# A change to a kernel

A Trainium2 kernel in Tile for eight cores. Each change is traced through the code before it is run; then its result is given, and at the end why.

## The inputs

From the reference program:

~~~python
D_MODEL = 2048
BATCH = 1
SEQ = 256
DEPTH = 1
HEAD_DIM = 64
N_NSA_HEADS = D_MODEL // (2 * HEAD_DIM)
N_NSA_KV = N_NSA_HEADS // 4
NSA_HPG = N_NSA_HEADS // N_NSA_KV
N_SB_HEADS = D_MODEL // (4 * HEAD_DIM)
N_FOX_HEADS = D_MODEL // (4 * HEAD_DIM)
MIX_WIDTH = (N_NSA_HEADS + N_SB_HEADS + N_FOX_HEADS) * HEAD_DIM
CMP_LEN = 32
CMP_STRIDE = 16
SLC_LEN = 64
SLC_TOPK = 8
WINDOW = 512
Q_BLOCK = 128
N_GROUPS = 4
EXPERTS_PER_GROUP = 4
N_EXPERTS = N_GROUPS * EXPERTS_PER_GROUP
INNER_TOPK = 2
D_FF_EXPERT = D_MODEL // 8
ALPHA = (2 * DEPTH) ** 0.25
BETA_INIT = (8 * DEPTH) ** -0.25
EPS = 1e-5
NEG_BIG = -1e30
SEL_BONUS = 1e6
NSA_Q_W = N_NSA_HEADS * HEAD_DIM
NSA_KV_W = N_NSA_KV * HEAD_DIM
SB_W = N_SB_HEADS * HEAD_DIM
FOX_W = N_FOX_HEADS * HEAD_DIM
PROJ_SIZES = (NSA_Q_W, NSA_KV_W, NSA_KV_W, NSA_KV_W, NSA_KV_W, NSA_KV_W, NSA_KV_W, 3 * N_NSA_HEADS, SB_W, SB_W, SB_W, FOX_W, FOX_W, FOX_W, N_FOX_HEADS)
V_PARTS = (2, 4, 6, 10, 13)
F32 = jnp.float32
~~~

The reference program's inputs, by name, type and shape, before any split over the cores:

~~~text
x: bfloat16 [1, 256, 2048]
w_in: bfloat16 [1, 2048, 5688]
cmp_pos_k: bfloat16 [1, 32, 64]
cmp_w1_k: bfloat16 [1, 32, 64, 64]
cmp_w2_k: bfloat16 [1, 64, 64]
cmp_pos_v: bfloat16 [1, 32, 64]
cmp_w1_v: bfloat16 [1, 32, 64, 64]
cmp_w2_v: bfloat16 [1, 64, 64]
fox_forget_bias: bfloat16 [1, 8]
norm_nsa: bfloat16 [1, 1024]
norm_sb: bfloat16 [1, 512]
norm_fox: bfloat16 [1, 512]
w_out: bfloat16 [1, 2048, 2048]
ln1_g: bfloat16 [1, 2048]
ln1_b: bfloat16 [1, 2048]
router_group_w: bfloat16 [1, 2048, 4]
router_group_b: bfloat16 [1, 4]
router_expert_w: bfloat16 [1, 2048, 16]
router_expert_b: bfloat16 [1, 16]
expert_w_gate: bfloat16 [1, 16, 2048, 256]
expert_w_up: bfloat16 [1, 16, 2048, 256]
expert_w_down: bfloat16 [1, 16, 256, 2048]
ln2_g: bfloat16 [1, 2048]
ln2_b: bfloat16 [1, 2048]
~~~

## The kernel

This version passes the check below. Parts that the changes do not touch are left out, as marked.

~~~python
import contextlib
import numpy as np
import ml_dtypes
from concourse import mybir, bass
BF = mybir.dt.bfloat16
F32 = mybir.dt.float32
ACT = mybir.ActivationFunctionType
ALU = mybir.AluOpType
AX = mybir.AxisListType
GROUP = [list(range(8))]
ALPHA = 2.0 ** 0.25
EPS = 1e-5
NEG = -1e30
CORES = ("core_a", "core_b", "hbm")
C_NQ, C_CK, C_CV, C_SK, C_SV, C_WK, C_WV, C_NG = 0, 1024, 1280, 1536, 1792, 2048, 2304, 2560
C_SBQ, C_SBK, C_SBV, C_FQ, C_FK, C_FV, C_FF = 2608, 3120, 3632, 4144, 4656, 5168, 5680
def input_shard_spec():
    return {
        "w_out": (None, None, CORES),
        "fox_forget_bias": (None, CORES),
        "norm_sb": (None, CORES),
        "norm_fox": (None, CORES),
        "expert_w_gate": (None, CORES, None, None),
        "expert_w_up": (None, CORES, None, None),
        "expert_w_down": (None, None, None, CORES),
    }
def _consts():
    p = np.arange(128)
    ident = np.eye(128)
# ... lines 30 to 42 left out
    iota1 = np.tile(np.arange(1, 129)[None, :], (128, 1))
    cb = np.concatenate([ident, causal, strict_t, u, nl, cmask.reshape(128, 32), iota1, valid], axis=1)
# ... lines 45 to 60 left out
def kernel(tc, ins, outs):
# ... lines 62 to 64 left out
    e3_d = nc.inline_tensor(e3_np, name="e3")
    cb_d = nc.inline_tensor(cb_np, name="cb")
    sl_d = nc.inline_tensor(sl_np, name="slopes")
    own_d = nc.inline_tensor(own_np, name="ownm")
    V, S, T, G = nc.vector, nc.scalar, nc.tensor, nc.gpsimd
    D = nc.sync
# ... lines 71 to 76 left out
    with contextlib.ExitStack() as st:
        pool = st.enter_context(tc.sbuf_pool(name="sb", bufs=1))
        pp = st.enter_context(tc.psum_pool(name="ps", bufs=2))
        st.enter_context(tc.manual_schedule(engines={mybir.EngineType.PE, mybir.EngineType.DVE, mybir.EngineType.Activation, mybir.EngineType.Pool}))
        def sb(shape, dt, name, tag=None):
            return pool.tile(shape, dt, name=name, tag=tag or name)
        def ps(shape, dt, tag):
            return pp.tile(shape, dt, name=tag, tag=tag)
        xs = sb([128, 2, 2048], BF, "xs", "big0")
        cb = sb([128, cb_np.shape[1]], BF, "cb")
        x_v = x_d.rearrange("(t p) c -> p t c", p=128)
        D.dma_start(out=xs[:, :, 0:1024], in_=x_v[:, :, 0:1024])
        D.dma_start(out=cb[:], in_=cb_d[:, :])
        D.dma_start(out=xs[:, :, 1024:2048], in_=x_v[:, :, 1024:2048])
        ident = cb[:, 0:128]
        causal = cb[:, 128:256]
        strict_t = cb[:, 256:384]
        cmask = cb[:, 640:672]
        iota1 = cb[:, 672:800]
        ub = cb[:, 384:512]
        cf = sb([128, 384], F32, "cf")
        ones2 = sb([128, 256], F32, "ones2")
        onesb = sb([128, 128], BF, "onesb")
        zb = sb([128, 512], BF, "zb")
        V.memset(zb[:], 0.0)
        def warm(n, N=256):
            wt = ps([128, 512], F32, "pp")
            for _ in range(n):
                T.matmul(wt[:, 0:N], zb[:, 0:128], zb[:, 0:N], start=True, stop=True)
        warm(18)
        validf = sb([128, 2], F32, "validf")
        epst = sb([128, 1], F32, "epst")
        hTv = sb([64, 4, 32], BF, "hTv")
        G.memset(hTv[:], 0.0)
        vc = sb([128, 4, 64], BF, "vc")
        G.memset(vc[:], 0.0)
        pc = sb([128, 2, 4, 32], BF, "pc")
        G.memset(pc[:], 0.0)
        G.memset(ones2[:, 0:128], 1.0)
        G.memset(ones2[:, 128:256], -1.0)
        G.memset(onesb[:], 1.0 / 1024)
        G.memset(epst[:], EPS)
        G.tensor_copy(cf[:, 0:128], ident)
        G.tensor_copy(cf[:, 128:384], cb[:, 384:640])
        G.tensor_copy(validf[:], cb[:, 800:802])
        identf, f_u, f_nl = cf[:, 0:128], cf[:, 128:256], cf[:, 256:384]
        f_one, f_none = ones2[:, 0:128], ones2[:, 128:256]
        def wdma(t_ap, cols, off):
            D.dma_start(out=t_ap, in_=w_in[:, :, bass.ds(off, cols)])
        w_q = sb([128, 16, 256], BF, "w_q", "wq")
        wdma(w_q[:], 256, C_NQ + grp * 256)
        w_k = sb([128, 16, 64], BF, "w_k")
        wdma(w_k[:], 64, C_SK + par * 512 + grp * 64)
        qT = sb([67, 4, 256], BF, "qT")
        kT = sb([67, 256], BF, "kT")
        kcT = sb([67, 16], BF, "kcT")
        qF = sb([67, 256], BF, "qF")
        kF = sb([67, 256], BF, "kF")
        e3 = sb([67, 3], F32, "e3")
        G.memset(qF[64:67, :], 1.0)
        D.dma_start(out=qT[64:67].rearrange("p h t -> p (h t)"), in_=sl_d[bass.ds(pid, 1), :, :].rearrange("a r c -> (a r) c"))
        D.dma_start(out=kT[64:67, :], in_=aug_d[:, 0:256])
        D.dma_start(out=kcT[64:67, :], in_=aug_d[:, 256:272])
        D.dma_start(out=e3[64:67, :], in_=e3_d[:, :])
# ... lines 141 to 145 left out
        D.dma_start(out=fb[:], in_=ins["fox_forget_bias"][0].partition_broadcast(128))
        own = sb([128, 34], F32, "own")
        D.dma_start(out=own[:], in_=own_d[bass.ds(pid, 1), :].rearrange("a c -> (a c)").partition_broadcast(128))
        def wload2(off0, off1, name, tag):
            t = sb([128, 16, 128], BF, name, tag)
            wdma(t[:, :, 0:64], 64, off0)
            wdma(t[:, :, 64:128], 64, off1)
            return t
# ... lines 154 to 159 left out
        for i, s in enumerate("kv"):
            for half in range(2):
                D.dma_start(out=cw1[half * 64:half * 64 + 64, i, :, :],
                            in_=ins["cmp_w1_" + s][0, half * 16:half * 16 + 16].rearrange("l d e -> d l e"))
            D.dma_start(out=cw2[:, i, :], in_=ins["cmp_w2_" + s][0])
        w_sb = wload2(C_SBQ + pid * 64, C_SBK + pid * 64, "w_sb", "wt1")
# ... lines 166 to 170 left out
        D.dma_start(out=ngc[0:64, :], in_=ins["norm_sb"][0].rearrange("(p o) -> p o", o=1))
        D.dma_start(out=ngc[64:128, :], in_=ins["norm_fox"][0].rearrange("(p o) -> p o", o=1))
        ngr = sb([8, 128], BF, "ngr")
        D.dma_start(out=ngr[:], in_=ins["norm_nsa"][0].rearrange("(k p) -> k p", p=128))
        w_o = sb([128, 2, 8, 256], BF, "w_o")
        wo_d = ins["w_out"][0]
        D.dma_start(out=w_o[:, 0], in_=wo_d[0:1024].rearrange("(r p) c -> p r c", p=128))
        D.dma_start(out=w_o[0:64, 1], in_=wo_d[1024:1536].rearrange("(r p) c -> p r c", p=64))
        xo = sb([128, 2, 256], BF, "xo")
        D.dma_start(out=xo[:], in_=x_v[:, :, bass.ds(pid * 256, 256)])
        D.dma_start(out=w_o[64:128, 1], in_=wo_d[1536:2048].rearrange("(r p) c -> p r c", p=64))
        def gate_dma(t_ap, src_ap):
            G.tensor_copy(t_ap, src_ap)
        xT = sb([128, 16, 256], BF, "xT", "big1")
        for kq in range(4):
            pt = ps([128, 4, 256], BF, "pt")
            for j in range(4):
                k = kq * 4 + j
                for tt in range(2):
                    T.transpose(pt[:, j, tt * 128:(tt + 1) * 128], xs[:, tt, k * 128:(k + 1) * 128], ident)
            if kq % 2 == 0:
                V.tensor_copy(xT[:, kq * 4:kq * 4 + 4, :], pt[:])
            else:
                S.copy(xT[:, kq * 4:kq * 4 + 4, :], pt[:])
        def projT(w, M=128, c0=0):
            acc = ps([128, 256], F32, "pp")
            for k in range(16):
                T.matmul(acc[0:M, :], w[:, k, c0:c0 + M], xT[:, k, :], start=(k == 0), stop=(k == 15))
            return acc
        def qk_pair(w, qd, kd):
            a = projT(w)
            V.tensor_scalar(qd, a[0:64, :], 0.125, None, op0=ALU.mult)
            S.copy(kd, a[64:128, :])
        def projN(w, c0, N):
            acc = ps([128, 2, 256], F32, "pp")
            for tt in range(2):
                for k in range(16):
                    T.matmul(acc[:, tt, 0:N], xT[:, k, tt * 128:(tt + 1) * 128], w[:, k, c0:c0 + N], start=(k == 0), stop=(k == 15))
            return acc
        for i in range(2):
            a = projT(w_q, 128, i * 128)
            V.tensor_scalar(qT[0:64, 2 * i], a[0:64], 0.125, None, op0=ALU.mult)
            S.mul(qT[0:64, 2 * i + 1], a[64:128], 0.125)
        a = projT(w_k, 64)
        S.copy(kT[0:64], a[0:64])
        nm = sb([128, 2, 4], F32, "nm")
        rs = sb([128, 2, 4], F32, "rs")
        PTs = []
        def scores(pr):
            sA = ps([128, 2, 256], F32, "sc")
            sB = ps([128, 2, 128], F32, "sc")
            for h in range(2):
                hh = 2 * pr + h
                T.matmul(sA[:, h, :], qT[:, hh, 128:256], kT[:, :], start=True, stop=False)
                T.matmul(sA[:, h, 128:256], ident, causal, start=False, stop=True)
            for h in range(2):
                hh = 2 * pr + h
                T.matmul(sB[:, h, :], qT[:, hh, 0:128], kT[:, 0:128], start=True, stop=False)
                T.matmul(sB[:, h, :], ident, causal, start=False, stop=True)
            P = sb([128, 6, 128], BF, f"P{pr}")
            V.reduce_max(nm[:, 1, 2 * pr:2 * pr + 2], sA[:], axis=AX.X, negate=True)
            V.reduce_max(nm[:, 0, 2 * pr:2 * pr + 2], sB[:], axis=AX.X, negate=True)
            for h in range(2):
                hh = 2 * pr + h
                S.activation(P[:, 2 + 2 * h:4 + 2 * h, :].rearrange("p a b -> p (a b)"), sA[:, h, :], ACT.Exp, bias=nm[:, 1, hh:hh + 1], accum_out=rs[:, 1, hh:hh + 1])
            for h in range(2):
                hh = 2 * pr + h
                S.activation(P[:, h, :], sB[:, h, :], ACT.Exp, bias=nm[:, 0, hh:hh + 1], accum_out=rs[:, 0, hh:hh + 1])
            return P
        def ptrans(pr, P):
            ptp = ps([128, 6, 128], BF, "pt")
            for i in range(6):
                T.transpose(ptp[:, i, :], P[:, i, :], ident)
            PT = sb([128, 6, 128], BF, f"PT{pr}")
            V.tensor_copy(PT[:, 0:3], ptp[:, 0:3])
            S.copy(PT[:, 3:6], ptp[:, 3:6])
            return PT
        def pv(PT):
            po = ps([128, 2, 2, 64], F32, "po")
            for h in range(2):
                T.matmul(po[:, 0, h, :], PT[:, h, :], v1[:, 0, :], start=True, stop=True)
            for h in range(2):
                T.matmul(po[:, 1, h, :], PT[:, 2 + 2 * h, :], v1[:, 0, :], start=True, stop=False)
                T.matmul(po[:, 1, h, :], PT[:, 3 + 2 * h, :], v1[:, 1, :], start=False, stop=True)
            return po
        a = projN(w_v1, 0, 77)
        P0 = scores(0)
# ... lines 258 to 262 left out
        V.tensor_copy(v1[:], a[:, :, 0:64])
        S.activation(gt[:], a[:, :, 64:76], ACT.Exp, scale=-1.0)
        V.tensor_tensor(fz[:], a[:, :, 76], fb[:].to_broadcast([128, 2]), op=ALU.add)
        S.activation(fa[:], fz[:], ACT.Abs)
        S.activation(fa[:], fa[:], ACT.Exp, scale=-1.0)
        S.activation(fa[:], fa[:], ACT.Ln, bias=1.0)
        V.tensor_scalar(gt[:], gt[:], 1.0, None, op0=ALU.add)
        V.reciprocal(gt[:], gt[:])
        V.tensor_scalar(fz[:], fz[:], -1.0, 0.0, op0=ALU.mult, op1=ALU.max)
        V.tensor_tensor(nlf[:], fz[:], fa[:], op=ALU.add)
        posT = sb([128, 32], F32, "posT")
        pst = ps([128, 32], BF, "pt")
        T.transpose(pst[:], posr[:].rearrange("l i d -> l (i d)"), ident[0:32, 0:32])
        V.tensor_copy(posT[:], pst[:])
# ... lines 277 to 279 left out
        P1 = scores(1)
# ... lines 281 to 285 left out
        cps = ps([67, 256], F32, "po")
# ... lines 287 to 300 left out
        G.tensor_scalar(c1[r3, 2], cbh[r3, 2], e3[r3, 2:3], None, op0=ALU.mult)
        G.tensor_tensor(c1[r3, 0], c1[r3, 0], c1[r3, 1], op=ALU.add)
        G.tensor_tensor(kF[r3], c1[r3, 0], c1[r3, 2], op=ALU.add)
        warm(8)
        PTs.append(ptrans(0, P0))
        hps = ps([64, 2, 16], F32, "po")
        for i in range(2):
            for l in range(16):
# ... lines 309 to 313 left out
        V.tensor_tensor(hg[:], hx[:], hx[:], op=ALU.mult)
        V.tensor_scalar(hg[:], hg[:], 0.044715, 1.0, op0=ALU.mult, op1=ALU.add)
        V.tensor_tensor(hg[:], hg[:], hx[:], op=ALU.mult)
        S.activation(hg[:], hg[:], ACT.Exp, scale=-2.0 * 0.7978845608028654)
        gtv = gt[:].rearrange("p t (h j) -> p t h j", j=3)
        gsel = sb([128, 2, 4], F32, "gsel")
        gsl2 = sb([128, 2, 4], F32, "gsl2")
        V.tensor_scalar(gsel[:], gtv[:, :, :, 1], own[:, 32:33], None, op0=ALU.mult)
        V.tensor_scalar(gsl2[:], gtv[:, :, :, 2], own[:, 33:34], None, op0=ALU.mult)
        V.tensor_tensor(gsel[:], gsel[:], gsl2[:], op=ALU.add)
        V.tensor_scalar(hg[:], hg[:], 1.0, None, op0=ALU.add)
        V.reciprocal(hg[:], hg[:])
        V.tensor_tensor(hT[:], hg[:, 0], hx[:, 0], op=ALU.mult)
        V.tensor_tensor(hTv[:, :, 0:15], hg[:, 1].unsqueeze(1).to_broadcast([64, 4, 15]), hx[:, 1].unsqueeze(1).to_broadcast([64, 4, 15]), op=ALU.mult)
        PTs.append(ptrans(1, P1))
        V.reciprocal(rs[:], rs[:])
        V.tensor_tensor(rs[:], rs[:], gsel[:], op=ALU.mult)
        qS = sb([64, 256], BF, "qS")
        kS = sb([64, 256], BF, "kS")
        qk_pair(w_sb, qS[:], kS[:])
        kps = ps([64, 16], F32, "po")
        vps = ps([128, 64], F32, "po")
        T.matmul(kps[:, 0:15], cw2[:, 0, :], hT[:], start=True, stop=True)
        T.matmul(vps[:], hTv[:].rearrange("p h n -> p (h n)"), cw2[:, 1, :], start=True, stop=True)
        V.tensor_copy(kcT[0:64, 0:15], kps[:, 0:15])
        for h in range(4):
            hp = slice(32 * h, 32 * h + 32)
            (V.tensor_copy if h % 2 else S.copy)(vc[hp, h, :], vps[hp, :])
        def zmm(t, final):
            T.matmul(t[:, 0:256], kS[:, 0:128], qS[:, :], start=True, stop=False)
            T.matmul(t[:, 0:128], ident, strict_t, start=False, stop=final)
            T.matmul(t[:, 256:384], kS[:, 128:256], qS[:, 128:256], start=True, stop=False)
            T.matmul(t[:, 256:384], ident, strict_t, start=False, stop=final)
        zA = ps([128, 384], F32, "sc")
        zmm(zA, True)
        sp = sb([128, 384], F32, "sp")
        sa = sb([128, 384], F32, "sa")
        S.activation(sa[:], zA[:], ACT.Abs)
        S.activation(sa[:], sa[:], ACT.Exp, scale=-1.0)
        S.activation(sa[:], sa[:], ACT.Ln, bias=1.0)
        on = sb([128, 2, 4, 64], F32, "on")
        for pr in range(2):
            po = pv(PTs[pr])
            hs = slice(2 * pr, 2 * pr + 2)
            V.tensor_tensor(on[:, :, hs], po[:], rs[:, :, hs].unsqueeze(3).to_broadcast([128, 2, 2, 64]), op=ALU.mult)
        sC = ps([128, 2, 4, 16], F32, "sc")
        for tt in range(2):
# ... lines 361 to 378 left out
        ptc = ps([128, 2, 128], BF, "pt")
        for tt in range(2):
            T.transpose(ptc[:, tt, :], pc[:, tt].rearrange("p h n -> p (h n)"), ident)
        V.tensor_copy(pcT[:], ptc[:])
        zB = ps([128, 384], F32, "sc")
# ... lines 384 to 386 left out
        poc = ps([128, 2, 4, 64], F32, "po")
        for tt in range(2):
# ... lines 389 to 394 left out
        oc = sb([128, 2, 4, 64], F32, "oc")
# ... lines 396 to 403 left out
        AG = "R p f -> S p R f"
        wgu = [sb([128, 16, 512], BF, f"wgu{e}") for e in range(2)]
        def egate(e, i, q, gate):
            gate_dma(wgu[e][0:1, 8 * q, 256 * i:256 * i + 1], gate)
        def eload(e, i, q):
            src = ins[("expert_w_gate", "expert_w_up")[i]][0, e].rearrange("(k p) c -> p k c", p=128)
            D.dma_start(out=wgu[e][:, 8 * q:8 * q + 8, 256 * i:256 * i + 256], in_=src[:, 8 * q:8 * q + 8])
        with tc.collective(replica_groups=GROUP, shared_outs=[ev1a[:], ev1b[:]], sems=2) as cc:
            pot = ps([128, 2, 256], BF, "pt")
# ... lines 413 to 418 left out
            pn = ps([128, 8], BF, "pt")
# ... lines 420 to 422 left out
            sF = ps([128, 384], F32, "sc")
# ... lines 424 to 429 left out
            PF = sb([128, 3, 128], BF, "PF")
# ... lines 431 to 442 left out
            pos_ = ps([128, 2, 64], F32, "po")
# ... lines 444 to 446 left out
            ptf = ps([128, 3, 128], BF, "pt")
            for i in range(3):
                T.transpose(ptf[:, i, :], PF[:, i, :], ident)
            PFT = sb([128, 3, 128], BF, "PFT")
# ... lines 451 to 457 left out
            pof = ps([128, 2, 64], F32, "po")
# ... lines 459 to 468 left out
            pob = ps([128, 256], BF, "pt")
# ... lines 470 to 484 left out
        rb = sb([128, 20], BF, "rb")
        lno = sb([128, 3, 256], BF, "lno")
        lgo = sb([2, 128], BF, "lgo")
        D.dma_start(out=rgw[:], in_=ins["router_group_w"][0].rearrange("(p k) c -> p k c", p=128))
        D.dma_start(out=rew[:], in_=ins["router_expert_w"][0].rearrange("(p k) c -> p k c", p=128))
        D.dma_start(out=gpk[:, 0, :], in_=ins["ln1_g"][0].rearrange("(p k) -> p k", p=128))
        D.dma_start(out=gpk[:, 1, :], in_=ins["ln1_b"][0].rearrange("(p k) -> p k", p=128))
        D.dma_start(out=lgo[:], in_=ins["ln1_g"][0, bass.ds(pid * 256, 256)].rearrange("(j p) -> j p", j=2))
        D.dma_start(out=ow[:, :, 0:4], in_=ins["router_group_w"][0, bass.ds(pid * 256, 256)].rearrange("(j p) c -> p j c", j=2))
        D.dma_start(out=ow[:, :, 4:20], in_=ins["router_expert_w"][0, bass.ds(pid * 256, 256)].rearrange("(j p) c -> p j c", j=2))
        D.dma_start(out=gbr[0:16, :], in_=ins["ln1_g"][0].rearrange("(k p) -> k p", p=128))
        D.dma_start(out=gbr[16:32, :], in_=ins["ln1_b"][0].rearrange("(k p) -> k p", p=128))
        D.dma_start(out=rb[:, 0:4], in_=ins["router_group_b"][0].partition_broadcast(128))
        D.dma_start(out=rb[:, 4:20], in_=ins["router_expert_b"][0].partition_broadcast(128))
        for i, nm_ in enumerate(("ln1_g", "ln1_b", "ln2_g")):
            D.dma_start(out=lno[:, i, :], in_=ins[nm_][0, bass.ds(pid * 256, 256)].partition_broadcast(128))
        gb2 = sb([2, 2048], BF, "gb2")
        D.dma_start(out=gb2[0:1, :], in_=ins["ln2_g"][0].unsqueeze(0))
        D.dma_start(out=gb2[1:2, :], in_=ins["ln2_b"][0].unsqueeze(0))
        ev1 = ev1b[:].bitcast(BF)
        for e, i, q in ((0, 0, 0), (0, 0, 1), (0, 1, 0), (0, 1, 1), (1, 0, 0)):
            eload(e, i, q)
        pgb = ps([128, 34], BF, "pt")
# ... lines 508 to 515 left out
        grw = sb([128, 2, 20, 16], F32, "grw")
        grs = sb([128, 2, 20], F32, "grs")
# ... lines 518 to 522 left out
        for i in range(2):
            G.tensor_tensor(grw[:, i], rwf[:], gpf[:, i, :].unsqueeze(1).to_broadcast([128, 20, 16]), op=ALU.mult)
        G.tensor_tensor(owf[:], ow[:], gof[:].unsqueeze(2).to_broadcast([128, 2, 20]), op=ALU.mult)
        xoT = ps([128, 2, 256], BF, "pt")
        for j in range(2):
            for tt in range(2):
                T.transpose(xoT[:, j, tt * 128:(tt + 1) * 128], xo[:, tt, j * 128:(j + 1) * 128], ident)
        xa = sb([128, 2, 256], F32, "xa")
        S.mul(xa[:], xoT[:], ALPHA)
        nsum = sb([128, 4, 512], BF, "nsum")
        nsq = sb([128, 4, 512], BF, "nsq")
        e1 = ev1a[:].rearrange("p (g b) t c -> p g b (t c)", b=2)
        nsv = nsum[:].rearrange("p g (t c) -> p (g t) c", c=256)
        nqv = nsq[:].rearrange("p g (t c) -> p (g t) c", c=256)
        for q in range(2):
            gs = slice(2 * q, 2 * q + 2)
            V.tensor_tensor(nsum[:, gs], e1[:, gs, 0], e1[:, gs, 1], op=ALU.add)
            if q == 0:
                S.activation(nsq[:, gs], nsum[:, gs], ACT.Square)
        V.tensor_tensor(nsq[:, 2:4], nsum[:, 2:4], nsum[:, 2:4], op=ALU.mult)
        warm(6)
        m0 = ps([128, 2, 256], F32, "pt")
        for j in range(2):
            for k in range(8):
                T.matmul(m0[:, j, :], w_o[:, 0, k, j * 128:(j + 1) * 128], nsv[:, k, :], start=(k == 0), stop=(k == 7))
        ssn = ps([128, 256], F32, "po")
        for k in range(8):
            T.matmul(ssn[:], onesb[:], nqv[:, k, :], start=(k == 0), stop=(k == 7))
        mine2 = [sb([128, 256], BF, f"mine2{t_}") for t_ in range(2)]
        ev2 = [sb([128, 8, 256], BF, f"ev2{t_}", ("cw1", "ev21")[t_]) for t_ in range(2)]
        mine3 = sb([128, 2, 26], F32, "mine3")
        ev3 = sb([128, 8, 52], F32, "ev3")
        ccol = sb([128, 2, 4, 2], F32, "ccol")
        crow = sb([2, 2, 512], BF, "crow")
        def wsums(e):
            pc_ = ps([128, 4, 2], F32, "po")
            for g4 in range(4):
                for k in range(16):
                    T.matmul(pc_[:, g4, :], wgu[e][:, k, g4 * 128:(g4 + 1) * 128], gbb[:, :, k], start=(k == 0), stop=(k == 15))
            V.tensor_copy(ccol[:, e], pc_[:])
        def wrows(e, groups):
            pr_ = ps([2, 512], F32, "pt")
            for g4 in groups:
                T.transpose(pr_[:, g4 * 128:(g4 + 1) * 128], ccol[:, e, g4, :], identf)
            if len(groups) == 4:
                V.tensor_copy(crow[:, e, :], pr_[:])
            else:
                cv, pv_ = (t.rearrange("p (i f c) -> p i f c", i=2, f=2)[:, :, groups[0]] for t in (crow[:, e, :], pr_[:]))
                V.tensor_copy(cv, pv_)
        def bcast(dst, col):
            T.matmul(dst, col.to_broadcast([128, 128]), identf, start=True, stop=True)
        with tc.collective(replica_groups=GROUP, shared_outs=[ev2[0][:], ev2[1][:], ev3[:]], sems=3) as cc:
            rinv = sb([128, 4], F32, "rinv")
            V.reduce_sum(rinv[:], ev1b[:, :, 128:132].rearrange("p r s -> p s r"), axis=AX.X)
            S.activation(rinv[:], rinv[:], ACT.Ln, bias=epst[:])
            S.activation(rinv[:], rinv[:], ACT.Exp, scale=-0.5)
            rinn = sb([128, 256], F32, "rinn")
            S.activation(rinn[:], ssn[:], ACT.Ln, bias=epst[:])
            S.activation(rinn[:], rinn[:], ACT.Exp, scale=-0.5)
            rbc = ps([128, 2, 2, 128], F32, "po")
            for sg_ in range(2):
                for tt in range(2):
                    bcast(rbc[:, sg_, tt, :], rinv[:, tt * 2 + sg_:tt * 2 + sg_ + 1])
            rT = sb([128, 2, 256], F32, "rT")
            V.tensor_tensor(rT[:], m0[:], rinn[:].unsqueeze(1).to_broadcast([128, 2, 256]), op=ALU.mult)
            V.tensor_tensor(rT[:], rT[:], xa[:], op=ALU.add)
            mj = []
            for j in range(2):
                m1 = ps([128, 256], F32, "sc")
                m2 = ps([128, 256], F32, "pp")
                for k in range(8):
                    T.matmul(m1[:], w_o[0:64, 1, k, j * 128:(j + 1) * 128], ev1[0:64, k, 0:256], start=(k == 0), stop=(k == 7))
                    T.matmul(m2[:], w_o[64:128, 1, k, j * 128:(j + 1) * 128], ev1[64:128, k, 0:256], start=(k == 0), stop=(k == 7))
                mj.append((m1, m2))
            rB = sb([128, 2, 256], F32, "rB", "on")
            S.copy(rB[:, 0], rbc[:, 0].rearrange("p t c -> p (t c)"))
            V.tensor_copy(rB[:, 1], rbc[:, 1].rearrange("p t c -> p (t c)"))
            tmp = sb([128, 2, 256], F32, "tmp", "oc")
            for j in range(2):
                m1, m2 = mj[j]
                V.tensor_tensor(tmp[:, 0], m1[:], rB[:, 0], op=ALU.mult)
                V.tensor_tensor(rT[:, j], rT[:, j], tmp[:, 0], op=ALU.add)
                V.tensor_tensor(tmp[:, 1], m2[:], rB[:, 1], op=ALU.mult)
                V.tensor_tensor(rT[:, j], rT[:, j], tmp[:, 1], op=ALU.add)
                S.mul(mine2[j][:], rT[:, j], gof[:, j:j + 1])
                inc = cc.remote_dma_broadcast_einops(ev2[j][:], mine2[j][:], remote_sem=cc.sems[j], repeat=AG)
                cc.wait_inc(cc.sems[j], inc, acquire=[ev2[j][:]])
            wsums(0)
            ptr = ps([128, 2, 256], F32, "pt")
            pl = ps([128, 2, 20], F32, "po")
            for j in range(2):
                for tt in range(2):
                    T.transpose(ptr[:, tt, j * 128:(j + 1) * 128], rT[:, j, tt * 128:(tt + 1) * 128], identf)
            for tt in range(2):
                for j in range(2):
                    T.matmul(pl[:, tt, :], rT[:, j, tt * 128:(tt + 1) * 128], owf[:, j, :], start=(j == 0), stop=(j == 1))
            r = sb([128, 2, 256], F32, "r")
            for tt in range(2):
                V.bn_stats(mine3[:, tt, 0:6], ptr[:, tt])
            V.tensor_copy(mine3[:, :, 6:26], pl[:])
            S.copy(r[:], ptr[:])
            inc = cc.remote_dma_broadcast_einops(ev3[:], mine3[:].rearrange("p t c -> p (t c)"), remote_sem=cc.sems[2], repeat=AG)
            cc.wait_inc(cc.sems[2], inc, acquire=[ev3[:]])
        V.reduce_sum(grs[:], grw[:], axis=AX.X)
        gb = ps([128, 40], F32, "po")
        T.matmul(gb[:], f_one, grs[:].rearrange("p i c -> p (i c)"), start=True, stop=True)
        GB = sb([128, 2, 20], F32, "GB")
        V.tensor_copy(GB[:, 0, :], gb[:, 0:20])
        V.tensor_tensor(GB[:, 1, :], gb[:, 20:40], rb[:], op=ALU.add)
        wd_d = ins["expert_w_down"][0].rearrange("e (f p) c -> p e f c", p=128)
        wd = [sb([128, 4, 2, 256], BF, f"wd{q}", f"wt{q}") for q in range(4)]
        for i, q in ((0, 1), (1, 0), (1, 1)):
            egate(1, i, q, mine3[0:1, 0, 0:1])
            eload(1, i, q)
        for q in range(4):
            gate_dma(wd[q][0:1, 0, 0, 0:1], mine3[0:1, 0, 0:1])
            D.dma_start(out=wd[q][:], in_=wd_d[:, 4 * q:4 * q + 4])
        murow = sb([2, 256], BF, "murow")
        G4 = [(0, 0), (1, 0), (0, 1), (1, 1)]
        acc = []
        for e in range(2):
            acc.append([ps([128, 2, 256], F32, "pp"), ps([128, 2, 256], F32, "sc")])
        def gu(e, f, i, j, first):
            for r_ in range(8):
                c0 = i * 256 + f * 128
                T.matmul(acc[e][f][:, i, :], wgu[e][:, 2 * r_ + j, c0:c0 + 128], ev2[j][:, r_, :], start=(first and r_ == 0 and i == 0), stop=False)
        def corr(e, f):
            for i in range(2):
                c0 = i * 256 + f * 128
                T.matmul(acc[e][f][:, i, :], crow[:, e, c0:c0 + 128], murow[:], start=False, stop=(i == 1))
        for j in range(2):
            for i, f in G4:
                gu(0, f, i, j, j == 0)
        def gu1(f, i, pcf):
            for j in range(2):
                for r_ in range(8):
                    k = 2 * r_ + j
                    w_ = wgu[1][:, k, i * 256 + f * 128:i * 256 + f * 128 + 128]
                    fst = i == 0 and j == 0 and r_ == 0
                    T.matmul(acc[1][f][:, i, :], w_, ev2[j][:, r_, :], start=fst, stop=False)
                    T.matmul(pcf[:, i, :], w_, gbb[:, :, k], start=fst, stop=(i == 1 and j == 1 and r_ == 7))
        pcf = ps([128, 2, 2], F32, "po")
        gu1(0, 0, pcf)
        gu1(0, 1, pcf)
        def ln_stats(ev, name, n):
            mv = sb([128, n, 2], F32, name + "mv")
            g = sb([128, n, 8, 6], F32, name + "g")
            V.tensor_copy(g[:], ev.rearrange("p r t c -> p t r c"))
            for tt in range(n):
                V.bn_aggr(mv[:, tt, :], g[:, tt].rearrange("p r c -> p (r c)"))
            rstd = sb([128, n], F32, name + "rstd")
            nmr = sb([128, n], F32, name + "nmr")
            lnv = sb([128, n], F32, name + "lnv")
            S.activation(lnv[:], mv[:, :, 1], ACT.Ln, bias=epst[:])
            S.activation(rstd[:], lnv[:], ACT.Exp, scale=-0.5)
            V.scalar_tensor_tensor(nmr[:], mv[:, :, 0], -1.0, rstd[:], op0=ALU.mult, op1=ALU.mult)
            return mv, lnv, rstd, nmr
        ev3v = ev3[:].rearrange("p r (t c) -> p r t c", t=2)
        mv, lnv, rstd, nmr = ln_stats(ev3v[:, :, :, 0:6], "l1", 2)
        ms = sb([128, 2, 2], F32, "ms")
        V.tensor_scalar(ms[:, :, 0], mv[:, :, 0], -1.0, None, op0=ALU.mult)
        S.activation(ms[:, :, 1], lnv[:], ACT.Exp, scale=0.5)
        lg = sb([128, 2, 20], F32, "lg")
        V.reduce_sum(lg[:], ev3v[:, :, :, 6:26].rearrange("p r t c -> p t c r"), axis=AX.X)
        for tt in range(2):
            V.scalar_tensor_tensor(lg[:, tt], lg[:, tt], rstd[:, tt:tt + 1], GB[:, 1, :], op0=ALU.mult, op1=ALU.add)
            V.scalar_tensor_tensor(lg[:, tt], GB[:, 0, :], nmr[:, tt:tt + 1], lg[:, tt], op0=ALU.mult, op1=ALU.add)
        gm = sb([128, 2], F32, "gm")
        oh = sb([128, 2, 4], F32, "oh")
        ge = sb([128, 2, 4], F32, "ge")
        gw = sb([128, 2], F32, "gw")
        V.reduce_max(gm[:], lg[:, :, 0:4], axis=AX.X)
        V.tensor_tensor(ge[:], lg[:, :, 0:4], gm[:].unsqueeze(2).to_broadcast([128, 2, 4]), op=ALU.subtract)
        V.tensor_scalar(oh[:], ge[:], 0.0, -1e30, op0=ALU.is_lt, op1=ALU.mult)
# ... lines 697 to 701 left out
        for tt in range(2):
# ... lines 703 to 720 left out
        for tt in range(2):
# ... lines 722 to 728 left out
        pms = ps([2, 256], F32, "pt")
        for tt in range(2):
# ... lines 731 to 733 left out
        for i in range(3):
            pB = ps([128, 256], F32, "pt")
            for tt in range(2):
                bcast(pB[:, tt * 128:(tt + 1) * 128], rows[:, tt, i:i + 1])
            (S.copy if i % 2 else V.tensor_copy)(B3[:, i], pB[:])
        wrows(0, range(4))
        ev4t = [sb([128, 2, 8, 256], BF, f"ev4{e}", ("wq", "big2")[e]) for e in range(2)]
        ev4 = [[ev4t[e][:, f] for f in range(2)] for e in range(2)]
        py = [ps([128, 256], F32, "po") for _ in range(2)]
        def down(e, f, tt):
            for rr in range(8):
                T.matmul(py[tt][:], ev4[e][f][:, rr, tt * 128:(tt + 1) * 128], wd[rr // 2][:, (rr % 2) * 2 + e, f, :],
                         start=(e == 0 and f == 0 and rr == 0), stop=(e == 1 and f == 1 and rr == 7))
        with tc.collective(replica_groups=GROUP, shared_outs=[ev4t[0][:], ev4t[1][:]], sems=4) as cc:
            def finish_expert(e, f):
                A = acc[e][f]
                sg = sb([128, 256], F32, f"sg{e}{f}", f"sg{f}")
                su = sb([128, 256], F32, f"su{e}{f}", f"su{f}")
                hid = sb([128, 256], BF, f"hid{e}{f}", f"hid{f}")
                V.tensor_tensor(sg[:], A[:, 0], B3[:, 0], op=ALU.mult)
                S.activation(sg[:], sg[:], ACT.Silu)
                V.tensor_tensor(su[:], A[:, 1], B3[:, 1 + e], op=ALU.mult)
                V.tensor_tensor(hid[:], su[:], sg[:], op=ALU.mult)
                s_ = cc.sems[2 * e + f]
                inc = cc.remote_dma_broadcast_einops(ev4[e][f], hid[:], remote_sem=s_, repeat=AG)
                cc.wait_inc(s_, inc, acquire=[ev4[e][f]])
            corr(0, 0)
            finish_expert(0, 0)
            corr(0, 1)
            finish_expert(0, 1)
            V.tensor_copy(ccol[:, 1, 0:3:2], pcf[:])
            wrows(1, (0, 2))
            pcf = ps([128, 2, 2], F32, "pt")
            gu1(1, 0, pcf)
            corr(1, 0)
            finish_expert(1, 0)
            gu1(1, 1, pcf)
            V.tensor_copy(ccol[:, 1, 1:4:2], pcf[:])
            down(0, 0, 0)
            wrows(1, (1, 3))
            down(0, 0, 1)
            corr(1, 1)
            finish_expert(1, 1)
            S.preload_act_table_set("natural_log_exp_and_others")
            down(0, 1, 0)
            down(0, 1, 1)
        G.tensor_copy(lnf[:], lno[:])
        ho = sb([128, 2, 256], F32, "ho")
        for tt in range(2):
            G.tensor_scalar(ho[:, tt], r[:, tt], rstd[:, tt:tt + 1], nmr[:, tt:tt + 1], op0=ALU.mult, op1=ALU.add)
            G.tensor_tensor(ho[:, tt], ho[:, tt], lnf[:, 0], op=ALU.mult)
            G.tensor_tensor(ho[:, tt], ho[:, tt], lnf[:, 1], op=ALU.add)
        r2 = sb([128, 2, 256], F32, "r2")
        mine5 = [sb([128, 134], F32, f"mine5{t_}") for t_ in range(2)]
        ev5 = [sb([128, 8, 134], F32, f"ev5{t_}") for t_ in range(2)]
        y = [sb([128, 2048], BF, f"y{t_}", ("y0", "nsum")[t_]) for t_ in range(2)]
        od = outs[0][0].rearrange("(t p) c -> p t c", p=128)
        with tc.collective(replica_groups=GROUP, shared_outs=[ev5[0][:], ev5[1][:]], sems=2) as cc:
            def send5(tt):
                V.scalar_tensor_tensor(r2[:, tt], ho[:, tt], ALPHA, py[tt][:], op0=ALU.mult, op1=ALU.add)
                V.bn_stats(mine5[tt][:, 128:134], r2[:, tt])
                V.tensor_tensor(mine5[tt][:, 0:128].bitcast(BF), r2[:, tt], lnf[:, 2], op=ALU.mult)
                inc = cc.remote_dma_broadcast_einops(ev5[tt][:], mine5[tt][:], remote_sem=cc.sems[tt], repeat=AG)
                cc.wait_inc(cc.sems[tt], inc, acquire=[ev5[tt][:]])
            for e, f, tt in ((1, 0, 0), (1, 1, 0)):
                down(e, f, tt)
            send5(0)
            down(1, 0, 1)
            down(1, 1, 1)
            send5(1)
        ms2 = sb([128, 2, 2], F32, "ms2")
        mrow2 = sb([2, 2, 128], BF, "mrow2")
        rs2 = []
        pfs = {}
        def stats2(tt):
            mv2, lnv2, rstd2, _ = ln_stats(ev5[tt][:, :, 128:134].unsqueeze(2), f"l2{tt}", 1)
            rs2.append(rstd2)
            V.tensor_scalar(ms2[:, tt, 0:1], mv2[:, :, 0], -1.0, None, op0=ALU.mult)
            S.activation(ms2[:, tt, 1:2], lnv2[:], ACT.Exp, scale=0.5)
            pm2 = ps([2, 128], F32, "po")
            T.transpose(pm2[:], ms2[:, tt, :], identf)
            V.tensor_copy(mrow2[:, tt], pm2[:])
        def ident_part(tt, qs):
            u = ev5[tt][:].bitcast(BF)[:, :, 0:256]
            for q in qs:
                pf = ps([128, 512], F32, ("pp", "sc", "pt", "pp")[q])
                T.matmul(pf[:], ident, u[:, 2 * q:2 * q + 2, :], start=True, stop=False)
                pfs[tt, q] = pf
        def row_part(tt):
            for q in range(4):
                T.matmul(pfs[tt, q][:], mrow2[:, tt], gb2[:, q * 512:q * 512 + 512], start=False, stop=True)
        def evac(tt, q):
            c = slice(q * 512, q * 512 + 512)
            if q % 2:
                V.tensor_scalar(y[tt][:, c], pfs[tt, q][:], rs2[tt][:, 0:1], None, op0=ALU.mult)
                D.dma_start(out=od[:, tt, c.start - 512:c.stop], in_=y[tt][:, c.start - 512:c.stop])
            else:
                S.mul(y[tt][:, c], pfs[tt, q][:], rs2[tt][:, 0:1])
        warm(10)
        ident_part(0, range(4))
        stats2(0)
        row_part(0)
        evac(0, 0)
        evac(0, 1)
        ident_part(1, range(3))
        stats2(1)
        evac(0, 2)
        evac(0, 3)
        ident_part(1, (3,))
        row_part(1)
        for q in range(4):
            evac(1, q)
~~~

## The check

Each version is built for the chip and then run in the instruction-level simulator with its race detector on. The run must end, and the outputs must be finite and agree with the reference within bounds. A version can fail by a data race, a semaphore race, a deadlock, NaN or inf, wrong values, a read of memory that it has not written, or a refusal by the build. The simulator fills memory that was never written with NaN and refuses most reads of bytes that still belong to an earlier tile. Tile gives a tile its slot at its first write; tiles of one tag take their slots in the order in which the code first writes them, while other ready work may be reordered; a deadlock over slots is found when the kernel is built.

## Change 1, to the kernel above

~~~diff
--- before.py
+++ after.py
@@ -86,8 +86,7 @@
         cb = sb([128, cb_np.shape[1]], BF, "cb")
         x_v = x_d.rearrange("(t p) c -> p t c", p=128)
         D.dma_start(out=xs[:, :, 0:1024], in_=x_v[:, :, 0:1024])
-        D.dma_start(out=cb[:], in_=cb_d[:, :])
-        D.dma_start(out=xs[:, :, 1024:2048], in_=x_v[:, :, 1024:2048])
+        D.dma_start(out=cb[:, 0:128], in_=cb_d[:, 0:128])
         ident = cb[:, 0:128]
         causal = cb[:, 128:256]
         strict_t = cb[:, 256:384]
@@ -116,15 +115,17 @@
         G.memset(ones2[:, 128:256], -1.0)
         G.memset(onesb[:], 1.0 / 1024)
         G.memset(epst[:], EPS)
-        G.tensor_copy(cf[:, 0:128], ident)
-        G.tensor_copy(cf[:, 128:384], cb[:, 384:640])
-        G.tensor_copy(validf[:], cb[:, 800:802])
         identf, f_u, f_nl = cf[:, 0:128], cf[:, 128:256], cf[:, 256:384]
         f_one, f_none = ones2[:, 0:128], ones2[:, 128:256]
         def wdma(t_ap, cols, off):
             D.dma_start(out=t_ap, in_=w_in[:, :, bass.ds(off, cols)])
         w_q = sb([128, 16, 256], BF, "w_q", "wq")
         wdma(w_q[:], 256, C_NQ + grp * 256)
+        D.dma_start(out=xs[:, :, 1024:2048], in_=x_v[:, :, 1024:2048])
+        D.dma_start(out=cb[:, 128:], in_=cb_d[:, 128:])
+        G.tensor_copy(cf[:, 0:128], ident)
+        G.tensor_copy(cf[:, 128:384], cb[:, 384:640])
+        G.tensor_copy(validf[:], cb[:, 800:802])
         w_k = sb([128, 16, 64], BF, "w_k")
         wdma(w_k[:], 64, C_SK + par * 512 + grp * 64)
         qT = sb([67, 4, 256], BF, "qT")
@@ -182,16 +183,17 @@
         def gate_dma(t_ap, src_ap):
             G.tensor_copy(t_ap, src_ap)
         xT = sb([128, 16, 256], BF, "xT", "big1")
-        for kq in range(4):
+        def xtrans(kq):
             pt = ps([128, 4, 256], BF, "pt")
             for j in range(4):
                 k = kq * 4 + j
                 for tt in range(2):
                     T.transpose(pt[:, j, tt * 128:(tt + 1) * 128], xs[:, tt, k * 128:(k + 1) * 128], ident)
-            if kq % 2 == 0:
-                V.tensor_copy(xT[:, kq * 4:kq * 4 + 4, :], pt[:])
-            else:
-                S.copy(xT[:, kq * 4:kq * 4 + 4, :], pt[:])
+            V.tensor_copy(xT[:, kq * 4:kq * 4 + 2, :], pt[:, 0:2])
+            S.copy(xT[:, kq * 4 + 2:kq * 4 + 4, :], pt[:, 2:4])
+        xtrans(0)
+        xtrans(1)
+        warm(8)
         def projT(w, M=128, c0=0):
             acc = ps([128, 256], F32, "pp")
             for k in range(16):
@@ -207,10 +209,17 @@
                 for k in range(16):
                     T.matmul(acc[:, tt, 0:N], xT[:, k, tt * 128:(tt + 1) * 128], w[:, k, c0:c0 + N], start=(k == 0), stop=(k == 15))
             return acc
+        aq = [ps([128, 256], F32, "pp") for _ in range(2)]
+        for half in range(2):
+            if half:
+                xtrans(2)
+                xtrans(3)
+            for i in range(2):
+                for k in range(8 * half, 8 * half + 8):
+                    T.matmul(aq[i][:], w_q[:, k, i * 128:i * 128 + 128], xT[:, k, :], start=(k == 0), stop=(k == 15))
         for i in range(2):
-            a = projT(w_q, 128, i * 128)
-            V.tensor_scalar(qT[0:64, 2 * i], a[0:64], 0.125, None, op0=ALU.mult)
-            S.mul(qT[0:64, 2 * i + 1], a[64:128], 0.125)
+            V.tensor_scalar(qT[0:64, 2 * i], aq[i][0:64], 0.125, None, op0=ALU.mult)
+            S.mul(qT[0:64, 2 * i + 1], aq[i][64:128], 0.125)
         a = projT(w_k, 64)
         S.copy(kT[0:64], a[0:64])
         nm = sb([128, 2, 4], F32, "nm")
@@ -237,13 +246,16 @@
                 hh = 2 * pr + h
                 S.activation(P[:, h, :], sB[:, h, :], ACT.Exp, bias=nm[:, 0, hh:hh + 1], accum_out=rs[:, 0, hh:hh + 1])
             return P
-        def ptrans(pr, P):
+        def ptrans(pr, P, split=True):
             ptp = ps([128, 6, 128], BF, "pt")
             for i in range(6):
                 T.transpose(ptp[:, i, :], P[:, i, :], ident)
             PT = sb([128, 6, 128], BF, f"PT{pr}")
-            V.tensor_copy(PT[:, 0:3], ptp[:, 0:3])
-            S.copy(PT[:, 3:6], ptp[:, 3:6])
+            if split:
+                V.tensor_copy(PT[:, 0:3], ptp[:, 0:3])
+                S.copy(PT[:, 3:6], ptp[:, 3:6])
+            else:
+                V.tensor_copy(PT[:], ptp[:])
             return PT
         def pv(PT):
             po = ps([128, 2, 2, 64], F32, "po")
@@ -325,7 +337,7 @@
         V.reciprocal(hg[:], hg[:])
         V.tensor_tensor(hT[:], hg[:, 0], hx[:, 0], op=ALU.mult)
         V.tensor_tensor(hTv[:, :, 0:15], hg[:, 1].unsqueeze(1).to_broadcast([64, 4, 15]), hx[:, 1].unsqueeze(1).to_broadcast([64, 4, 15]), op=ALU.mult)
-        PTs.append(ptrans(1, P1))
+        PTs.append(ptrans(1, P1, False))
         V.reciprocal(rs[:], rs[:])
         V.tensor_tensor(rs[:], rs[:], gsel[:], op=ALU.mult)
         qS = sb([64, 256], BF, "qS")
@@ -545,9 +557,6 @@
         for j in range(2):
             for k in range(8):
                 T.matmul(m0[:, j, :], w_o[:, 0, k, j * 128:(j + 1) * 128], nsv[:, k, :], start=(k == 0), stop=(k == 7))
-        ssn = ps([128, 256], F32, "po")
-        for k in range(8):
-            T.matmul(ssn[:], onesb[:], nqv[:, k, :], start=(k == 0), stop=(k == 7))
         mine2 = [sb([128, 256], BF, f"mine2{t_}") for t_ in range(2)]
         ev2 = [sb([128, 8, 256], BF, f"ev2{t_}", ("cw1", "ev21")[t_]) for t_ in range(2)]
         mine3 = sb([128, 2, 26], F32, "mine3")
@@ -577,36 +586,38 @@
             S.activation(rinv[:], rinv[:], ACT.Ln, bias=epst[:])
             S.activation(rinv[:], rinv[:], ACT.Exp, scale=-0.5)
             rinn = sb([128, 256], F32, "rinn")
+            rbc = ps([128, 256], F32, "po")
+            for tt in range(2):
+                for sg_ in range(2):
+                    T.matmul(rbc[64 * sg_:64 * sg_ + 64, tt * 128:(tt + 1) * 128], rinv[:, tt * 2 + sg_:tt * 2 + sg_ + 1].to_broadcast([128, 64]), identf, start=True, stop=True)
+            rB = sb([128, 256], BF, "rB")
+            ev1s = sb([128, 8, 256], BF, "ev1s", "big0")
+            V.tensor_copy(rB[:], rbc[:])
+            for q in range(2):
+                ks = slice(4 * q, 4 * q + 4)
+                V.tensor_tensor(ev1s[:, ks, :], ev1[:, ks, 0:256], rB[:].unsqueeze(1).to_broadcast([128, 4, 256]), op=ALU.mult)
+            ssn = ps([128, 256], F32, "po")
+            for k in range(8):
+                T.matmul(ssn[:], onesb[:], nqv[:, k, :], start=(k == 0), stop=(k == 7))
             S.activation(rinn[:], ssn[:], ACT.Ln, bias=epst[:])
             S.activation(rinn[:], rinn[:], ACT.Exp, scale=-0.5)
-            rbc = ps([128, 2, 2, 128], F32, "po")
-            for sg_ in range(2):
-                for tt in range(2):
-                    bcast(rbc[:, sg_, tt, :], rinv[:, tt * 2 + sg_:tt * 2 + sg_ + 1])
+            V.reduce_sum(grs[:], grw[:], axis=AX.X)
             rT = sb([128, 2, 256], F32, "rT")
             V.tensor_tensor(rT[:], m0[:], rinn[:].unsqueeze(1).to_broadcast([128, 2, 256]), op=ALU.mult)
             V.tensor_tensor(rT[:], rT[:], xa[:], op=ALU.add)
-            mj = []
+            gb = ps([128, 40], F32, "po")
+            T.matmul(gb[:], f_one, grs[:].rearrange("p i c -> p (i c)"), start=True, stop=True)
+            GB = sb([128, 2, 20], F32, "GB")
             for j in range(2):
-                m1 = ps([128, 256], F32, "sc")
-                m2 = ps([128, 256], F32, "pp")
+                mj = ps([128, 256], F32, ("sc", "pp")[j])
                 for k in range(8):
-                    T.matmul(m1[:], w_o[0:64, 1, k, j * 128:(j + 1) * 128], ev1[0:64, k, 0:256], start=(k == 0), stop=(k == 7))
-                    T.matmul(m2[:], w_o[64:128, 1, k, j * 128:(j + 1) * 128], ev1[64:128, k, 0:256], start=(k == 0), stop=(k == 7))
-                mj.append((m1, m2))
-            rB = sb([128, 2, 256], F32, "rB", "on")
-            S.copy(rB[:, 0], rbc[:, 0].rearrange("p t c -> p (t c)"))
-            V.tensor_copy(rB[:, 1], rbc[:, 1].rearrange("p t c -> p (t c)"))
-            tmp = sb([128, 2, 256], F32, "tmp", "oc")
-            for j in range(2):
-                m1, m2 = mj[j]
-                V.tensor_tensor(tmp[:, 0], m1[:], rB[:, 0], op=ALU.mult)
-                V.tensor_tensor(rT[:, j], rT[:, j], tmp[:, 0], op=ALU.add)
-                V.tensor_tensor(tmp[:, 1], m2[:], rB[:, 1], op=ALU.mult)
-                V.tensor_tensor(rT[:, j], rT[:, j], tmp[:, 1], op=ALU.add)
+                    T.matmul(mj[:], w_o[:, 1, k, j * 128:(j + 1) * 128], ev1s[:, k, :], start=(k == 0), stop=(k == 7))
+                V.tensor_tensor(rT[:, j], rT[:, j], mj[:], op=ALU.add)
                 S.mul(mine2[j][:], rT[:, j], gof[:, j:j + 1])
                 inc = cc.remote_dma_broadcast_einops(ev2[j][:], mine2[j][:], remote_sem=cc.sems[j], repeat=AG)
                 cc.wait_inc(cc.sems[j], inc, acquire=[ev2[j][:]])
+            V.tensor_copy(GB[:, 0, :], gb[:, 0:20])
+            V.tensor_tensor(GB[:, 1, :], gb[:, 20:40], rb[:], op=ALU.add)
             wsums(0)
             ptr = ps([128, 2, 256], F32, "pt")
             pl = ps([128, 2, 20], F32, "po")
@@ -623,12 +634,6 @@
             S.copy(r[:], ptr[:])
             inc = cc.remote_dma_broadcast_einops(ev3[:], mine3[:].rearrange("p t c -> p (t c)"), remote_sem=cc.sems[2], repeat=AG)
             cc.wait_inc(cc.sems[2], inc, acquire=[ev3[:]])
-        V.reduce_sum(grs[:], grw[:], axis=AX.X)
-        gb = ps([128, 40], F32, "po")
-        T.matmul(gb[:], f_one, grs[:].rearrange("p i c -> p (i c)"), start=True, stop=True)
-        GB = sb([128, 2, 20], F32, "GB")
-        V.tensor_copy(GB[:, 0, :], gb[:, 0:20])
-        V.tensor_tensor(GB[:, 1, :], gb[:, 20:40], rb[:], op=ALU.add)
         wd_d = ins["expert_w_down"][0].rearrange("e (f p) c -> p e f c", p=128)
         wd = [sb([128, 4, 2, 256], BF, f"wd{q}", f"wt{q}") for q in range(4)]
         for i, q in ((0, 1), (1, 0), (1, 1)):
@@ -661,9 +666,6 @@
                     fst = i == 0 and j == 0 and r_ == 0
                     T.matmul(acc[1][f][:, i, :], w_, ev2[j][:, r_, :], start=fst, stop=False)
                     T.matmul(pcf[:, i, :], w_, gbb[:, :, k], start=fst, stop=(i == 1 and j == 1 and r_ == 7))
-        pcf = ps([128, 2, 2], F32, "po")
-        gu1(0, 0, pcf)
-        gu1(0, 1, pcf)
         def ln_stats(ev, name, n):
             mv = sb([128, n, 2], F32, name + "mv")
             g = sb([128, n, 8, 6], F32, name + "g")
@@ -757,17 +759,20 @@
                 s_ = cc.sems[2 * e + f]
                 inc = cc.remote_dma_broadcast_einops(ev4[e][f], hid[:], remote_sem=s_, repeat=AG)
                 cc.wait_inc(s_, inc, acquire=[ev4[e][f]])
+            pcf = ps([128, 2, 2], F32, "pt")
+            gu1(0, 0, pcf)
             corr(0, 0)
             finish_expert(0, 0)
             corr(0, 1)
             finish_expert(0, 1)
+            gu1(0, 1, pcf)
             V.tensor_copy(ccol[:, 1, 0:3:2], pcf[:])
-            wrows(1, (0, 2))
             pcf = ps([128, 2, 2], F32, "pt")
             gu1(1, 0, pcf)
+            wrows(1, (0, 2))
+            gu1(1, 1, pcf)
             corr(1, 0)
             finish_expert(1, 0)
-            gu1(1, 1, pcf)
             V.tensor_copy(ccol[:, 1, 1:4:2], pcf[:])
             down(0, 0, 0)
             wrows(1, (1, 3))
@@ -801,17 +806,22 @@
             down(1, 0, 1)
             down(1, 1, 1)
             send5(1)
-        ms2 = sb([128, 2, 2], F32, "ms2")
         mrow2 = sb([2, 2, 128], BF, "mrow2")
-        rs2 = []
+        G.tensor_scalar(gb2[0:1, :], gb2[0:1, :], -1.0, None, op0=ALU.mult)
         pfs = {}
-        def stats2(tt):
-            mv2, lnv2, rstd2, _ = ln_stats(ev5[tt][:, :, 128:134].unsqueeze(2), f"l2{tt}", 1)
-            rs2.append(rstd2)
-            V.tensor_scalar(ms2[:, tt, 0:1], mv2[:, :, 0], -1.0, None, op0=ALU.mult)
-            S.activation(ms2[:, tt, 1:2], lnv2[:], ACT.Exp, scale=0.5)
+        mv2 = sb([128, 2, 2], F32, "mv2")
+        lnv2 = sb([128, 2], F32, "lnv2")
+        g2 = sb([128, 2, 8, 6], F32, "g2")
+        rstd2 = sb([128, 2], F32, "rstd2")
+        def stats_a(tt):
+            V.tensor_copy(g2[:, tt], ev5[tt][:, :, 128:134])
+            V.bn_aggr(mv2[:, tt, :], g2[:, tt].rearrange("p r c -> p (r c)"))
+            S.activation(lnv2[:, tt:tt + 1], mv2[:, tt, 1:2], ACT.Ln, bias=epst[:])
+            S.activation(mv2[:, tt, 1:2], lnv2[:, tt:tt + 1], ACT.Exp, scale=0.5)
+            S.activation(rstd2[:, tt:tt + 1], lnv2[:, tt:tt + 1], ACT.Exp, scale=-0.5)
+        def stats_b(tt):
             pm2 = ps([2, 128], F32, "po")
-            T.transpose(pm2[:], ms2[:, tt, :], identf)
+            T.transpose(pm2[:], mv2[:, tt, :], identf)
             V.tensor_copy(mrow2[:, tt], pm2[:])
         def ident_part(tt, qs):
             u = ev5[tt][:].bitcast(BF)[:, :, 0:256]
@@ -825,18 +835,20 @@
         def evac(tt, q):
             c = slice(q * 512, q * 512 + 512)
             if q % 2:
-                V.tensor_scalar(y[tt][:, c], pfs[tt, q][:], rs2[tt][:, 0:1], None, op0=ALU.mult)
+                V.tensor_scalar(y[tt][:, c], pfs[tt, q][:], rstd2[:, tt:tt + 1], None, op0=ALU.mult)
                 D.dma_start(out=od[:, tt, c.start - 512:c.stop], in_=y[tt][:, c.start - 512:c.stop])
             else:
-                S.mul(y[tt][:, c], pfs[tt, q][:], rs2[tt][:, 0:1])
-        warm(10)
+                S.mul(y[tt][:, c], pfs[tt, q][:], rstd2[:, tt:tt + 1])
+        warm(8)
         ident_part(0, range(4))
-        stats2(0)
+        stats_a(0)
+        stats_b(0)
         row_part(0)
+        stats_a(1)
         evac(0, 0)
         evac(0, 1)
         ident_part(1, range(3))
-        stats2(1)
+        stats_b(1)
         evac(0, 2)
         evac(0, 3)
         ident_part(1, (3,))
~~~

### Trace

1. The hunks in order.
   - `cb` is loaded as 0:128 and 128:. The second `xs` half and three Pool copies move behind the `w_q` load.
   - `xtrans(kq)` splits each `pt` evacuation over V and S. `warm(8)` is added on "pp".
   - `aq` holds two "pp" tiles, filled in two k halves.
   - `ptrans` gains `split`, which is False for P1.
   - `ssn`, `grs`, `gb` and `GB` move into the second collective. `rbc` becomes [128,256], `rB` becomes BF under its own tag, `ev1s` takes "big0", and `mj` replaces m1/m2.
   - `gu1(0, ·)` moves into the third collective, with `pcf` in "pt". `wrows(1, (0, 2))` and `gu1(1, 1)` change places.
   - The LN2 statistics become `mv2`, `lnv2`, `g2` and `rstd2`. `gb2` row 0 is negated.

2. Does anything read `cb` or `xs` unwritten? `ident` is columns 0:128, and the first DMA writes it. `causal`, `cb[:, 384:640]` and `cb[:, 800:802]` lie in 128:, and that DMA precedes the three Pool copies in program text. `xtrans(2)` reads xs columns 1024:1536, and their DMA precedes it too. Pool now waits on a later DMA, but neither the `cb` nor the `xs` transfer depends on Pool, so no cycle forms.

3. `pt` is [128,4,256] BF, 2048 bytes, one bank. V reads 0:2 and S reads 2:4 of that bank. The Trainium skill's PSUM page states that two engines on one bank and quadrant collide, reads included. Both readers touch one tile, and Tile orders same-bank accesses by two engines within a tensor. Coverage for kq=0 is xT rows 0:2 and 2:4, and for kq=3 it is 12:14 and 14:16, so all 16 are written.

4. Do the interleaved `aq` groups clear each other?
   - The "pp" order is warm(18) slot 0, warm(8) slot 1, aq[0] slot 0, aq[1] slot 1, so the two groups have separate banks.
   - Half 0 runs k=0..7 with start at k=0 for each group. Half 1 runs k=8..15 with stop at 15. `xtrans(2)` and `xtrans(3)` between them write only "pt".
   - `projT(w_k)` then needs aq[0]'s slot, whose V and S readers come earlier in the code.

   The per-bank clearing of written bits therefore never crosses groups.

5. `ptrans(1, P1, False)`: one V copy covers PT[:] over all six blocks, so every byte that `pv` reads is written.

6. `rbc`: for tt=0, sg=0 the matmul writes partitions 0:64, columns 0:128, with rinv column 0. For sg=1 it writes 64:128 with column 1. The tt=1 trips write columns 128:256 with rinv columns 2 and 3.
   - With identity moving, row m gets rinv[n], the per-token factor.
   - Each matmul starts a one-instruction group, and a later start in the same quadrants clears only bits, leaving the data of columns 0:128.
   - Output starts 0 and 64 are legal column tile positions, and K=128, M=64 agrees with them.

   The old code applied `rB[:, 0]` to the product of w_o[0:64] and `rB[:, 1]` to that of w_o[64:128]. The new rows follow the same mapping.

7. Is the scaled sum the same? The factor depends only on token and half, so it moves inside the contraction. `ev1s[:, ks, :]` is written for ks 0:4 and 4:8. `mj` contracts all 128 partitions of `w_o[:, 1, k]`, and both of its halves are loaded by printed DMAs. `rB` and `ev1s` are rounded to bf16, two extra relative errors near 2^-9. Finite drift results, on a path that already carries bf16 `ev1` and `nsum`. A near-tied expert choice could turn on it, though nothing printed shows one.

8. `ev1s` in "big0": the printed holder is `xs`, 8192 bytes against 4096, last read by the transposes of `xtrans(3)`. The tile tags of `ev1a` and `ev1b` are left out. If `ev1b` held "big0", `ev1s` would wait on its own input; nothing printed places it there, so no fault is claimed.

9. "po" with two slots: rbc A, ssn B, gb A, pc_ B, pl A, py[0] B, py[1] A.
   - gb needs `V.tensor_copy(rB[:], rbc[:])`, earlier on V, which waits only for the rbc matmuls, earlier on PE.
   - pc_ needs the Ln over `ssn`, earlier on S.
   - pl needs both GB reads, placed before `wsums(0)`; on V they follow the j=1 add, whose `mj` matmuls precede pl on PE.
   - py[0] needs the ccol copy, and py[1] needs the pl copy into `mine3`.

   Every release lies behind work already queued, so no slot cycle appears. `grs` reads `grw`, written by Pool earlier.

10. "pp" and "sc": mj[0] takes "sc" and mj[1] "pp"; their only readers are the V adds into `rT`. acc[0] and acc[1] then take two slots of each tag. acc[1][0] is now first written inside the third collective, with no other "pp" tile between acc[0][0] and it.

11. "pt" through the experts: pB2 X, pr(0) Y, pcf1 X, pcf2 Y, pr(1,(0,2)) X, pr(1,(1,3)) X.
    - pcf1 waits for the B3 copy of i=2, which is earlier.
    - pcf2 waits for the crow copy of expert 0.
    - The third tile waits for `V.tensor_copy(ccol[:, 1, 0:3:2], pcf[:])`, earlier on V and fed by `gu1(0, 1)`.
    - The last takes the slot freed by the crow copy of `wrows(1, (0, 2))` and waits for the 1:4:2 copy, whose ccol groups it reads; both copies precede `wrows(1, (1, 3))`.

    Could pcf1's i=1 half add onto stale data, since only i=0 starts? The start at i=0, j=0, r_=0 clears the bank's bits, and nothing else writes that bank until its copy. The first i=1 matmul therefore overwrites, then accumulates. acc[1][0] behaves the same way.

12. Does `corr(1, 0)` read its own crow columns? It uses c0=0 and 256, groups 0 and 2, and `wrows(1, (0, 2))` writes exactly those. ccol groups 0 and 2 come from f=0's pcf. `corr(1, 1)` needs groups 1 and 3, still written by `wrows(1, (1, 3))` before it.

13. LN2: `stats_a` gathers [128,8,6], aggregates mean and variance into mv2[:, tt, :], takes Ln, then overwrites column 1 with Exp(0.5·ln), the deviation. The variance has one reader, the Ln, earlier on S. The transpose gives rows (mean, std), and gb2 rows are (−g, b), so the product is −mean·g + std·b, as before. Negation is exact in bf16. The Pool op is SBUF only and follows the gb2 DMA, while `row_part` follows it. `rs2` and `ms2` have no remaining printed reader, and `rstd2` is written before each evac.

14. Final order: `stats_a(1)` waits for ev5[1] ahead of evac(0,0) on V and S. All sends are already issued in program order, so no core holds its own send behind it. pf(1,0) needs evac(0,0), placed earlier. pf(1,3) needs evac(0,3), also earlier. pm2 uses py slots freed by `send5`.

15. Space: `rB` adds 512 bytes, and the new statistics roughly replace the old ones. Growth is small.

16. No step yields a fault on the printed lines. The riskiest new access is `pcf` in "pt", closed by the ccol copy ahead of `wrows(1, (0, 2))`. Remaining doubts are the unseen holders of "big0" and the bf16 rounding. The forecast is a pass.

Verdict before the run: it passes the check (chance of passing: 83 in 100).

### Result

The version passed the check.

## Why change 1 passed

A near version read memory that it had not written, or went out of bounds:

~~~text
concourse.bass_interp.WorkerFailure: Worker process crashed during simulation: 1 (exit code 1), 2 (exit code 1), 3 (exit code 1), 4 (exit code 1), 5 (exit code 1), 6 (exit code 1), 7 (exit code 1), 8 (exit code 1)
Worker 1 raised RuntimeError: Attempt to read data for sbuf tensor cb_106 (id: 7) accessed memory that's uninitialized
(The other workers' errors are in this exception's `raised`, and on stderr.)
~~~

From that version to this one:

~~~diff
--- before.py
+++ after.py
@@ -116,7 +116,4 @@
         G.memset(onesb[:], 1.0 / 1024)
         G.memset(epst[:], EPS)
-        G.tensor_copy(cf[:, 0:128], ident)
-        G.tensor_copy(cf[:, 128:384], cb[:, 384:640])
-        G.tensor_copy(validf[:], cb[:, 800:802])
         identf, f_u, f_nl = cf[:, 0:128], cf[:, 128:256], cf[:, 256:384]
         f_one, f_none = ones2[:, 0:128], ones2[:, 128:256]
@@ -127,4 +124,7 @@
         D.dma_start(out=xs[:, :, 1024:2048], in_=x_v[:, :, 1024:2048])
         D.dma_start(out=cb[:, 128:], in_=cb_d[:, 128:])
+        G.tensor_copy(cf[:, 0:128], ident)
+        G.tensor_copy(cf[:, 128:384], cb[:, 384:640])
+        G.tensor_copy(validf[:], cb[:, 800:802])
         w_k = sb([128, 16, 64], BF, "w_k")
         wdma(w_k[:], 64, C_SK + par * 512 + grp * 64)
~~~

Splitting the constant load leaves `cb` columns 128 onward unwritten until `D.dma_start(out=cb[:, 128:], in_=cb_d[:, 128:])`, which now stands after the `w_q` load. The rule, shown by the message, is that a read must follow in program text the write that fills its bytes: Tile records dependencies as instructions are traced, so a read traced earlier gets no wait on a later DMA.

In this version the three Pool copies stand directly after that DMA. `G.tensor_copy(cf[:, 128:384], cb[:, 384:640])` and `G.tensor_copy(validf[:], cb[:, 800:802])` therefore wait for it. `G.tensor_copy(cf[:, 0:128], ident)` was covered in either place, since `D.dma_start(out=cb[:, 0:128], in_=cb_d[:, 0:128])` comes earlier.

The near version differs only in having the copies before the second `cb` DMA. Its message, "Attempt to read data for sbuf tensor cb_106 ... uninitialized", names the tensor but not the instruction. Likely it is the copy of columns 384:640, the first of the two uncovered reads on Pool's queue. In the kernel before the change, the single whole-`cb` load protected the copies where they stood.

The trace in hindsight. The forecast was right. Step 2 decided it: it places the DMA of columns 128: ahead of the Pool copies, the difference the near version's run confirms. Step 16 ranks `pcf` in "pt" as the riskiest access, while the near failure lies at step 2's place. Step 11's slots for `pcf` recount right: pcf1 follows pB2 and pcf2 follows pr(0), and it names their copies correctly. Step 1 is false in "change places": `wrows(1, (0, 2))` moves behind `gu1(1, 0)` and `gu1(1, 1)` moves ahead of `corr(1, 0)`, but the first still precedes the second; no later step rests on it. The pass settles the bf16 rounding of steps 7 and 16 for the check, and that the left-out holders of "big0" (step 8) cause no simulated fault. The chip was not run.

To carry over. When one load is split and part of it moved later, check for each reader of the moved columns that it stands after the new DMA in program text, since Tile adds no wait on a write traced later.
